# A change to a kernel

A Trainium2 kernel in Tile. Each change is traced through the code before it is run; then its result is given, and at the end why.

## The inputs

From the reference program:

~~~python
D_MODEL = 1024
BATCH = 1
SEQ = 256
DEPTH = 1
N_META = 16
GROUP_SIZE = 16
SSM_WIDTH = D_MODEL
N_GROUPS = SSM_WIDTH // GROUP_SIZE
STATE = 64
DT_MIN = 0.001
DT_MAX = 0.1
HEAD_DIM = 64
N_Q_HEADS = D_MODEL // HEAD_DIM
N_KV_HEADS = 2
GQA = N_Q_HEADS // N_KV_HEADS
Q_WIDTH = N_Q_HEADS * HEAD_DIM
KV_WIDTH = N_KV_HEADS * HEAD_DIM
WINDOW = 128
ATTN_BLOCK = 128
ROT_DIM = HEAD_DIM // 4
ROPE_THETA = 500000.0
IN_WIDTH = SSM_WIDTH + Q_WIDTH + 2 * KV_WIDTH + 2 * D_MODEL
N_EXPERTS = 32
TOP_K = 4
D_FF = D_MODEL
SWIGLU_LIMIT = 7.0
SWIGLU_ALPHA = 1.702
EXPERT_BLOCK = 128
RMS_EPS = 1e-5
NEG_INF = -1e30
kernel_name = "hybrid_s5_swa_moe_block"
~~~

The reference program's inputs, by name, type and shape:

~~~text
x: float32 [1, 256, 1024]
meta_tokens: float32 [16, 1024]
norm_mix: float32 [1, 1024]
w_in: float32 [1, 1024, 4352]
ssm_lam_re: float32 [1, 64, 64]
ssm_lam_im: float32 [1, 64, 64]
ssm_log_dt: float32 [1, 64]
ssm_b_re: float32 [1, 64, 64, 16]
ssm_b_im: float32 [1, 64, 64, 16]
ssm_c_re: float32 [1, 64, 16, 64]
ssm_c_im: float32 [1, 64, 16, 64]
ssm_d: float32 [1, 64, 16]
w_glu: float32 [1, 1024, 1024]
b_glu: float32 [1, 1024]
attn_sinks: float32 [1, 16]
w_br_ssm: float32 [1, 1024, 1024]
w_br_attn: float32 [1, 1024, 1024]
w_out: float32 [1, 1024, 1024]
norm_ffn: float32 [1, 1024]
w_router: float32 [1, 1024, 32]
b_router: float32 [1, 32]
w_gate_up: float32 [1, 32, 1024, 2048]
b_gate_up: float32 [1, 32, 2048]
w_down: float32 [1, 32, 1024, 1024]
b_down: float32 [1, 32, 1024]
norm_final: float32 [1024]
~~~

## The kernel

This version passes the check below. Parts that the changes do not touch are left out, as marked.

~~~python
import math
from contextlib import ExitStack
from itertools import chain
import numpy as np
import concourse.bass as bass
import concourse.tile as tile
from concourse import mybir
from concourse.bass import ds
from concourse._compat import with_exitstack
F32 = mybir.dt.float32
F32R = mybir.dt.float32r
BF = mybir.dt.bfloat16
I32 = mybir.dt.int32
U32 = mybir.dt.uint32
AF = mybir.ActivationFunctionType
OP = mybir.AluOpType
AX = mybir.AxisListType
D = 1024
NM = 16
NT = 256
L = NM + NT
E = 32
TS = 64
LIMIT = 7.0
ALPHA = 1.702
EPS = 1e-5
# ... lines 27 to 30 left out
BW = 8 * 2048
# ... lines 32 to 61 left out
class Ring:
    def __init__(self, eng):
        self.eng = eng
        self.todo, self.held, self.free, self.used = [], [], [], 0
    def add(self, parts):
        self.todo.append(parts)
    def slots(self, aps):
        new = [Slot(a) for a in aps]
        self.free += new
        self.pump()
        return new
    def pump(self):
        while self.free and len(self.held) < len(self.todo):
            sl = self.free.pop(0)
# ... lines 76 to 78 left out
    def get(self):
        sl = self.held[self.used]
        self.used += 1
        return sl.ap, sl
    def done(self, sl):
        if sl.keep:
            self.free.append(sl)
            self.pump()
    def retire(self, sl):
        sl.keep = False
        if sl in self.free:
            self.free.remove(sl)
    def idle(self, sl):
        return sl not in self.held[self.used:]
# ... lines 93 to 103 left out
def hybrid_block(ctx: ExitStack, tc: tile.TileContext, x, meta, norm_mix, w_in, lam_re, lam_im, log_dt,
                 b_re, b_im, c_re, c_im, d_skip, w_glu, b_glu, sinks, w_br_ssm, w_br_attn, w_out,
                 norm_ffn, w_router, b_router, w_gate_up, b_gate_up, w_down, b_down, norm_final,
                 consts, out, n_exp=E, dbg=None):
    nc = tc.nc
    ctx.enter_context(tc.manual_schedule())
    V, S, T, G = nc.vector, nc.scalar, nc.tensor, nc.gpsimd
    def pool(name, bufs=1, **kw):
# ... lines 112 to 115 left out
    def dump(name, t):
        if dbg is not None and name in dbg:
            nc.sync.dma_start(out=dbg[name], in_=t)
    _, cp = pool("consts")
    ctx.push(_)
    U_ = 2048
    NB = 5
    _, rp = pool("ring")
    ctx.push(_)
    r0 = Arena(rp, NB * U_, "r0")
    ring = Ring(nc.sync)
    _, dp = pool("scratch", space=bass.MemoryType.DRAM)
    ctx.push(_)
    ph, ps = pool("psum", space=bass.MemoryType.PSUM)
    def cols(src, c0, n=256):
# ... lines 131 to 135 left out
    for i in range(4):
        ring.add(cols(w_glu[0], 256 * i))
    for i in range(4):
        ring.add(cols(w_br_ssm[0], 256 * i))
    for i in range(4):
        parts = []
        for par in range(2):
            ap = w_br_attn[0][512 * par:512 * par + 512, 256 * i:256 * i + 256].rearrange("(c p) n -> p c n", p=64)
            parts.append((lambda t, par=par: t[64 * par:64 * par + 64].rearrange("p (k n) -> p k n", n=256), ap))
        ring.add(parts)
    for i in range(4):
        ring.add(cols(w_out[0], 256 * i))
    def gu_unit(e, k):
        return [(lambda t: t, w_gate_up[0, e, 128 * k:128 * k + 128, :])]
# ... lines 150 to 162 stand in the diff
    hS, pS = pool("state")
    hs, p_s = pool("ssm", side="right")
    warm = cp.tile([128, 1], F32, name="warm")
    G.memset(warm, 0.0)
    S.activation(warm, warm, AF.Exp)
    nhalf = cp.tile([128, 1], F32, name="nhalf")
    G.memset(nhalf, -0.5)
    xt = cp.tile([128, 2, D], F32, name="xt")
    xm = pS.tile([128, 8, 128], F32, tag="k0", name="xm").rearrange("p a b -> p (a b)")
    xs = x[0].rearrange("(t p) d -> p t d", p=128)
    nc.sync.dma_start(out=xt[:, 0], in_=xs[:, 0])
    nc.sync.dma_start(out=xm[:NM], in_=meta)
    nc.sync.dma_start(out=xt[:, 1], in_=xs[:, 1])
    ct = cp.tile([128, _CK], F32, name="ct")
    nc.sync.dma_start(out=ct, in_=consts[:, :_CK])
    rows = aA(8 * L, 128)
    for i, a in enumerate((norm_mix, d_skip.rearrange("l g h -> l (g h)"), norm_ffn, b_glu)):
        nc.sync.dma_start(out=rows[8 * i:8 * i + 8], in_=a.rearrange("l (k p) -> (l k) p", p=128))
    lamt = aA(8 * L + 128, 3, 128)[:32]
    G.dma_start(out=lamt[:, 0], in_=lam_re[0].rearrange("(j a) p -> j (a p)", a=2))
    G.dma_start(out=lamt[:, 1], in_=lam_im[0].rearrange("(j a) p -> j (a p)", a=2))
    ldt = p_s.tile([32, 2], F32, name="ldt")
    G.dma_start(out=ldt, in_=log_dt[0].rearrange("(j a) -> j a", a=2))
    cv, o = {}, 0
    for n, wd in _CONST:
        cv[n] = ct[:, o:o + wd] if o < _CK else None
# ... lines 189 to 195 stand in the diff
    for i, a in enumerate((b_re, b_im)):
        t = stf[:32, 2048 * i:2048 * i + 2048]
        nc.sync.dma_start(out=t, in_=a[0].rearrange("(j a) p h -> j (a p h)", a=2))
        raw.append(t)
    for i, a in enumerate((c_re, c_im)):
        t = stf[:32, 2048 * (i + 2):2048 * (i + 3)]
        for par in range(2):
# ... lines 203 to 209 stand in the diff
        r = cp.tile([128, 1], F32, tag="rstd", name="rstd", bufs=3)
        V.tensor_scalar(ms[:n], ms[:n], 1.0 / D, EPS, op0=OP.mult, op1=OP.add)
        G.tensor_tensor(r[:n], ms[:n], nhalf[:n], op=OP.pow)
        return r
    def bank(tag, name, bufs):
        return ps.tile([128, 512], F32, tag=tag, name=name, bufs=bufs)
    def mm_bank():
        return bank("mm", "pu", 2)
    def tr_bank():
        return bank("tr", "pt", 2)
    def bank2():
        return ps.tile([128, 2, 512], F32, tag="sc", name="sc", bufs=2)
    ssq = cp.tile([128, 4], F32, name="ssq")
# ... lines 223 to 233 left out
    pt = tr_bank()
# ... lines 235 to 237 left out
    nmix, dsk, nffn, bglu = (vecs[:, 8 * i:8 * i + 8] for i in range(4))
    V.tensor_scalar(bglu, bglu, 0.5, None, op0=OP.mult)
# ... lines 240 to 242 left out
    for k in range(8):
        pt = bank2()[:, 0] if k % 2 else mm_bank()
# ... lines 245 to 251 left out
    pt = tr_bank()
# ... lines 253 to 262 left out
    G.dma_start(out=snk, in_=bass.AP(tensor=sinks.tensor, offset=sinks.offset, ap=[[0, 128], [1, 16]]))
# ... lines 264 to 274 left out
    def unit():
        w, sl = ring.get()
        return w.rearrange("p (k n) -> p k n", n=256), sl
    def u_unit(i):
        w, sl = unit()
        for m2 in range(2):
            m = 2 * i + m2
            pu = mm_bank()
# ... lines 283 to 313 left out
        V.tensor_scalar(n, r, 1.4426950408889634, MAGIC, op0=OP.mult, op1=OP.add)
        V.tensor_scalar(n, n, MAGIC, None, op0=OP.subtract)
# ... lines 316 to 320 left out
        V.tensor_scalar(n, n, 127.0, 8388608.0, op0=OP.add, op1=OP.mult)
        V.tensor_copy(ni, n)
        V.scalar_tensor_tensor(dst, q, 1.0, ni.bitcast(F32), op0=OP.add, op1=OP.mult)
# ... lines 324 to 331 left out
    V.tensor_scalar(n_, n_, MAGIC, None, op0=OP.subtract)
    for c in (-6.28125, -1.9350051879882812e-3, -3.0199159819e-7):
        V.scalar_tensor_tensor(th, n_, c, th, op0=OP.mult, op1=OP.add)
    V.tensor_scalar(th, th, 0.5, None, op0=OP.mult)
    t2, sn, cs = tmp("t2"), tmp("sn"), tmp("cs")
    V.tensor_tensor(t2, th, th, op=OP.mult)
    def poly(q, cf):
        V.tensor_scalar(q, t2, cf[0], None, op0=OP.mult)
# ... lines 340 to 343 left out
    V.scalar_tensor_tensor(sn, sn, 1.0, th, op0=OP.add, op1=OP.mult)
    poly(cs, [(-1.0) ** i / fc(2 * i) for i in range(7, 0, -1)])
    V.tensor_scalar(cs, cs, 1.0, None, op0=OP.add)
# ... lines 347 to 350 left out
    V.scalar_tensor_tensor(q_, sn, 2.0, cs, op0=OP.mult, op1=OP.mult)
# ... lines 352 to 356 left out
        V.tensor_tensor(dr, ar, br, op=OP.mult)
        V.tensor_tensor(t1, ai, bi, op=OP.mult)
        V.tensor_tensor(di, ar, bi, op=OP.mult)
        V.tensor_tensor(dr, dr, t1, op=OP.subtract)
        V.tensor_tensor(t2, ai, br, op=OP.mult)
        V.tensor_tensor(di, di, t2, op=OP.add)
# ... lines 363 to 369 left out
    V.tensor_scalar(nr, ar, 1.0, None, op0=OP.subtract)
    V.tensor_tensor(den, lam[:, 0], lam[:, 0], op=OP.mult)
    V.tensor_tensor(q_, lam[:, 1], lam[:, 1], op=OP.mult)
    V.tensor_tensor(den, den, q_, op=OP.add)
# ... lines 374 to 376 left out
    V.tensor_tensor(fr, fr, q_, op=OP.add)
    V.tensor_tensor(fr, fr, den, op=OP.mult)
    V.tensor_tensor(fi, ai, lam[:, 0], op=OP.mult)
    V.tensor_tensor(q_, nr, lam[:, 1], op=OP.mult)
    V.tensor_tensor(fi, fi, q_, op=OP.subtract)
    V.tensor_tensor(fi, fi, den, op=OP.mult)
# ... lines 383 to 387 left out
    def state_weights(ch):
# ... lines 389 to 392 left out
        pa = lambda ri: pw[:, ri, 0:8, js].rearrange("p k j -> p j k")[:, :, :, None].to_broadcast([128, 4, 8, 16])
# ... lines 394 to 399 left out
    V.tensor_tensor(t1, bct[2], bc16(ar), op=OP.mult)
    V.tensor_tensor(t2_, bct[3], bc16(ai), op=OP.mult)
    V.tensor_tensor(cc[:, 0, 1], t1, t2_, op=OP.subtract)
    V.tensor_tensor(t1, bct[2], bc16(ai), op=OP.mult)
    V.tensor_tensor(t2_, bct[3], bc16(ar), op=OP.mult)
# ... lines 405 to 422 left out
    w, sl = unit()
    kvT = aA(8 * L + 768, 2, L)
    for j in range(2):
        pu = mm_bank()
# ... lines 427 to 430 left out
    for j, dst in ((0, kt), (1, vt)):
        pt = mm_bank()
# ... lines 433 to 438 left out
    for j in range(32):
        c0 = 32 * (j % 4)
        for ri in range(2):
            T.matmul(pk[c0:c0 + 32, j // 4], bd[:, ri, j], cw[:, j, ri, 0],
                     start=(ri == 0), stop=(ri == 1), tile_position=(0, c0))
    for q in range(4):
        s = slice(32 * q, 32 * q + 32)
        V.tensor_tensor(k0[s, :, s], pk[s], cv["k0m"][s][:, None, :].to_broadcast([32, 8, 32]), op=OP.mult)
    def turned(ch):
        wb = WB.pop(ch)
        wbT = p_s.tile([128, 2, 4, 128], F32, tag="wbT", name="wbT", bufs=2)
        for ri in range(2):
            pt = ps.tile([128, 4, 128], F32, tag="tr", name="pt", bufs=2)
            for j in range(4):
                T.transpose(pt[:, j], wb[:, ri, j].rearrange("p k h -> p (k h)"), ident)
            S.activation(wbT[:, ri], pt, AF.Copy)
# ... lines 455 to 460 stand in the diff
            wbT[ch + 1] = turned(ch + 1)
        w = wbT.pop(ch)
        for j2 in range(2):
            pu = bank2()
            for j in (2 * j2, 2 * j2 + 1):
                for ri in range(2):
                    for par in range(2):
                        g = 2 * (4 * ch + j) + par
                        T.matmul(pu[64 * par:64 * par + 64, j % 2, NJ * ri:NJ * ri + NJ],
                                 w[:, ri, j, 64 * par:64 * par + 64],
                                 U[g // 16][:, g % 16], start=True, stop=True, tile_position=(0, 64 * par))
            j0 = 4 * ch + 2 * j2
# ... lines 473 to 478 stand in the diff
    V.tensor_scalar(a1[:, 1], pw[:, 1, 8], -1.0, None, op0=OP.mult)
    a8 = pS.tile([128, 32], F32, name="a8")
    V.tensor_copy(a8, pw[:, 0, 8])
    close(hs)
    hb, pB = pool("late", side="right")
    aB = Arena(pB, BW, "aB")
    ta, tb = aB(8192, 2, 32, 4), aB(8448, 2, 32, 4)
    rt = aB(8704, 4, 16, 8)
    def rotate(v, n, i, nh):
        c = rope[:n, i, 0][:, None, :].to_broadcast([n, nh, 8])
        s = rope[:n, i, 1][:, None, :].to_broadcast([n, nh, 8])
        x1, x2 = v[:, :, 0:8], v[:, :, 8:16]
        r = [rt[:n, a, :nh] for a in range(4)]
        for dst, a, b, op in ((r[0], x1, c, OP.mult), (r[1], x2, s, OP.mult), (r[2], x2, c, OP.mult),
                              (r[3], x1, s, OP.mult), (x1, r[0], r[1], OP.subtract), (x2, r[2], r[3], OP.add)):
            V.tensor_tensor(dst, a, b, op=op)
            yield
    def recur(b0, b1, side):
        for b in range(b0, b1):
            prev, cur = st[:, :, :, 4 * b - 4:4 * b], st[:, :, :, 4 * b:4 * b + 4]
            V.tensor_tensor(ta, prev, a8[:, None, :, None].to_broadcast([128, 2, 32, 4]), op=OP.mult)
            V.tensor_tensor(tb, prev, a1[:, :, :, None].to_broadcast([128, 2, 32, 4]), op=OP.mult)
            V.tensor_tensor(cur, cur, ta, op=OP.add)
            next(side, None)
            V.tensor_tensor(cur, cur, tb[:, ::-1], op=OP.add)
            next(side, None)
        for _ in side:
# ... lines 506 to 514 stand in the diff
    G.dma_start(out=wr, in_=w_router[0].rearrange("(k p) e -> p k e", p=128))
    k_rope = chain(*(rotate(kt[:n, i].rearrange("p (h f) -> p h f", f=64), n, i, 2) for i, n, c in spans))
    recur(1, 20, k_rope)
    for i in range(4):
        w, sl = unit()
        for t, n, c in spans[:2]:
            pu = mm_bank()
            for k in range(8):
                T.matmul(pu[:, :256], hnT[:, k, c:c + n], w[:, k], start=(k == 0), stop=(k == 7))
            S.activation(qt[:, t].rearrange("p (c a f) -> p c a f", c=8, a=2)[:, 4 * (i % 2):4 * (i % 2) + 4, i // 2],
                         pu[:, :256].rearrange("p (c f) -> p c f", f=64), AF.Copy)
        ring.done(sl)
# ... lines 527 to 531 left out
    def gate_steps(i0, i1):
        for i in range(i0, i1):
            w, sl = unit()
            for m2 in range(2):
                pu = mm_bank()
# ... lines 537 to 542 left out
    for _ in gate_steps(0, 4):
# ... lines 544 to 549 left out
    G.tensor_scalar(snk8, snk, 8.0, None, op0=OP.mult)
    kT = aB(15360, 2, L)
    G.memset(kT[64:, 0], 0.0)
    G.memset(kT[:64, 1], 0.0)
    pt = tr_bank()
    for i, n, c in ((1, 128, 0), (0, 128, 128), (2, NM, 256)):
        T.transpose(pt[:, c:c + n], kt[:n, i], ident[:n, :n])
    for par in range(2):
        S.activation(kT[64 * par:64 * par + 64, par], pt[64 * par:64 * par + 64, :L], AF.Copy)
    qT = aB(6144, 2, 8, 128)
    for i in range(2):
        for h in range(2):
            pt = tr_bank().rearrange("p (c n) -> p c n", c=4)
# ... lines 563 to 581 stand in the diff
        for mm in (m, m + 1):
            p = py[:, mm - m, :NT].rearrange("p (t i) -> p t i", t=2)
            T.matmul(p[:, 1], k0[:, mm], uT[:, mm, 1, PADJ + 8:], start=True, stop=False, skip_group_check=True)
# ... lines 585 to 590 left out
        yv = aB(8192 + 256 * (m % 4), 2, NT)
        g1 = aB(9216 + 256 * (m % 4), 2, NT)
# ... lines 593 to 606 left out
        for x_ in late:
            next(x_, None)
        late.append(gelu())
        next(late[-1])
    for _ in late[-1]:
        pass
    dump("zT", zT)
    close(hS)
# ... lines 615 to 621 stand in the diff
    steps = [(i, hg, par, c2) for i in (1, 0) for hg in range(2) for par in range(2) for c2 in range(2)]
    st_ = {}
    PT = [aB(8192 + 1536 * par, 4, 3, 128) for par in range(2)]
    def span(i):
        o0 = 128 if i == 0 else 0
        return o0, L - o0, ((1, 2) if i == 0 else (0, 1, 2))
    def scores(n):
        i, hg, par, c2 = steps[n]
        o0, nk, _ = span(i)
# ... lines 631 to 636 left out
    def maxima(n):
        i, hg, par, c2 = steps[n]
        o0, nk, _ = span(i)
# ... lines 640 to 645 left out
    def exps(n):
        o0, nk, _ = span(steps[n][0])
        sc, pe, sm = st_[n]
        pv = pe.rearrange("p c k n -> p c (k n)")
        for c in range(2):
            S.activation(pv[:, c, o0:L], sc[:, c, :nk], AF.Exp, bias=sm[:, 2, c:c + 1], scale=0.125,
                         accum_out=sm[:, 3, c:c + 1])
        S.activation(sm[:, 1], sm[:, 1], AF.Exp, scale=0.125)
    def normalise(n):
        o0 = span(steps[n][0])[0]
        _, pe, sm = st_[n]
# ... lines 657 to 661 left out
    def transposes(n):
        i, hg, par, c2 = steps[n]
        o0, _, kks = span(i)
        pe = st_.pop(n)[1]
        for c in range(2):
            pt = tr_bank()
# ... lines 668 to 675 left out
        for kk in kks:
# ... lines 677 to 682 left out
    wt, pus, act = {}, {}, {}
# ... lines 684 to 689 left out
    class Block:
        def __init__(self, kind, m):
            self.kind, self.m, self.i, self.h = kind, m, m // 2, m % 2
        def hi(self):
            w, sl = take((self.kind, self.i), self.h)
# ... lines 695 to 709 left out
        def mm(self):
            if self.kind == "out":
                if self.h == 0:
                    pus[self.i] = bank2()
                pu = pus[self.i]
# ... lines 715 to 735 left out
        def e1(self):
# ... lines 737 to 739 left out
            elif self.kind == "glu":
                self.x = pa.tile([128, NT], F32, tag="sg", name="sg", bufs=2)
                S.activation(self.x, self.pu, AF.Tanh, scale=0.25, bias=bglu[:, m:m + 1])
        def e2(self):
# ... lines 744 to 746 left out
            elif self.kind == "ssm":
                V.scalar_tensor_tensor(mT[:, m], gt[:, m], 1.0, self.pu, op0=OP.add, op1=OP.mult)
            elif self.kind == "attn":
                mx = pa.tile([128, NT], F32, tag="sg", name="mx", bufs=2)
                V.scalar_tensor_tensor(mx, gt[:, 8 + m], 1.0, self.pu, op0=OP.add, op1=OP.mult)
                V.scalar_tensor_tensor(mT[:, m], mT[:, m], 0.25, mx, op0=OP.mult, op1=OP.add)
# ... lines 753 to 766 stand in the diff
                V.tensor_tensor(lo[:, self.m], self.x, hi[:, self.m].bitcast(F32), op=OP.subtract)
        def turn_out(self):
            if self.kind == "out" and self.h:
# ... lines 770 to 782 stand in the diff
    cuts = {}
    for q in range(4):
        cuts.setdefault(q // 2, []).append(("n", 2 * q, hnT[:, 2 * q:2 * q + 2, NM:]))
# ... lines 786 to 794 stand in the diff
    blocks[1].hi()
    ring.slots([aB(12288, U_)])
    for n in range(B + 2):
        at = lambda d: blocks[n + d] if 0 <= n + d < B else None
# ... lines 799 to 818 left out
        for nm, k, src in cuts.get(n, []):
            V.tensor_tensor(act[nm][1][:, k:k + 2], src, act[nm][0][:, k:k + 2].bitcast(F32), op=OP.subtract)
# ... lines 821 to 827 left out
        if 0 <= n - 1 < N:
            transposes(n - 1)
        if at(-1):
# ... lines 831 to 851 stand in the diff
    V.tensor_scalar(ms, ms, 1.0 / D, EPS, op0=OP.mult, op1=OP.add)
    G.tensor_tensor(rs2, ms, nhalf.to_broadcast([128, 2]), op=OP.pow)
    lg = pa.tile([128, 2, E], F32, name="lg")
# ... lines 855 to 862 stand in the diff
        V.max(m8[:, t], lg[:, t])
    for t in range(2):
        V.max_index(i8[:, t], m8[:, t], lg[:, t])
# ... lines 866 to 872 stand in the diff
                        f8[:, t, 0:4, None].to_broadcast([128, 4, E]), op=OP.is_equal)
    for t in range(2):
        V.tensor_reduce(sel[:, t], oh[:, t].rearrange("p r e -> p e r"), axis=AX.X, op=OP.add)
    pl = tr_bank()
    T.matmul(pl[:, :E], cv["tri"], sel[:, 0], start=True, stop=True)
    T.matmul(pl[:, E:2 * E], cv["ones"], sel[:, 0], start=True, stop=False)
    T.matmul(pl[:, E:2 * E], cv["tri"], sel[:, 1], start=False, stop=True)
# ... lines 880 to 928 stand in the diff
                lhs = xk(k)
            else:
                lhs, rhs, fin = selr, b3, None
            for c, p_ in ((0, pg), (D, pu)):
                for hf in range(2):
                    T.matmul(p_[64 * hf:64 * hf + 64], lhs, rhs[:, c + 512 * hf:c + 512 * hf + 512],
                             start=(k == -1), stop=(k == 7), tile_position=(0, 64 * hf), skip_group_check=True)
            if fin:
                fin()
            if mid:
                mid(k)
        g = pm.tile([128, 512], F32, tag="gs", name="gs", bufs=2)
        s = pm.tile([128, 512], F32, tag="sgm", name="sgm", bufs=1)
        V.tensor_scalar(g, pg, LIMIT, None, op0=OP.min)
        S.activation(s, g, AF.Sigmoid, scale=ALPHA)
        V.tensor_tensor(g, g, s, op=OP.mult)
        V.tensor_scalar(s, pu, LIMIT, -LIMIT, op0=OP.min, op1=OP.max)
# ... lines 946 to 968 stand in the diff
                hf = 1 - pp if odd else pp
                T.matmul(py[64 * pp:64 * pp + 64], lhs, rhs[:, 512 * hf:512 * hf + 512],
# ... lines 971 to 1054 stand in the diff
            with tc.If(ce > TS):
                col = pm.tile([128, 4], F32, name="col")
                for t in range(2):
                    V.tensor_copy(col[:, t:t + 1], slot[:, t, ds(ei, 1)])
                    V.tensor_copy(col[:, 2 + t:3 + t], gate[:, t, ds(ei, 1)])
# ... lines 1060 to 1098 stand in the diff
_INS = ["x", "meta_tokens", "norm_mix", "w_in", "ssm_lam_re", "ssm_lam_im", "ssm_log_dt", "ssm_b_re", "ssm_b_im",
        "ssm_c_re", "ssm_c_im", "ssm_d", "w_glu", "b_glu", "attn_sinks", "w_br_ssm", "w_br_attn", "w_out",
        "norm_ffn", "w_router", "b_router", "w_gate_up", "b_gate_up", "w_down", "b_down", "norm_final"]
_OUTS = [((1, 256, 1024), "float32")]
def kernel(**inputs):
    import concourse.bacc as _bacc
    import concourse.tile as _tile
    from concourse.bass_utils import run_bass_kernel_spmd as _run
    nc = _bacc.Bacc("TRN2", target_bir_lowering=False, num_devices=1)
    arrays, args = {}, []
    for name in _INS + ["consts"]:
# ... lines 1110 to 1112 left out
        args.append(nc.dram_tensor(f"in_{name}_dram", a.shape, mybir.dt.from_np(a.dtype), kind="ExternalInput").ap())
    for i, (shape, dtype) in enumerate(_OUTS):
        dt = mybir.dt.from_np(np.dtype(dtype))
        args.append(nc.dram_tensor(f"out_{i}_dram", shape, dt, kind="ExternalOutput").ap())
# ... lines 1117 to 1120 left out
~~~

## The check

Each version is built for the chip and then run in the instruction-level simulator with its race detector on. The run must end, and the outputs must be finite and agree with the reference within bounds. A version can fail by a data race, a semaphore race, a deadlock, NaN or inf, wrong values, a read of memory that it has not written, or a refusal by the build. The simulator fills memory that was never written with NaN and refuses most reads of bytes that still belong to an earlier tile. Tile gives a tile its slot at its first write; tiles of one tag take their slots in the order in which the code first writes them, while other ready work may be reordered; a deadlock over slots is found when the kernel is built.

## Change 1, to the kernel above

~~~diff
--- before.py
+++ after.py
@@ -150,13 +150,17 @@
     def dn_unit(e, q):
         ap = w_down[0, e, 256 * q:256 * q + 256, :].rearrange("(c p) n -> p c n", p=128)
         return [(lambda t: t.rearrange("p (c n) -> p c n", c=2), ap)]
+    def dn_half(e, c):
+        return [(lambda t: t[:, :D], w_down[0, e, 128 * c:128 * c + 128, :])]
     for e in range(n_exp + 1):
         if e < n_exp:
             for k in range(8):
                 ring.add(gu_unit(e, k))
         if e:
-            for q in range(4):
+            for q in range(3 if e == n_exp else 4):
                 ring.add(dn_unit(e - 1, q))
+    for c in (6, 7):
+        ring.add(dn_half(n_exp - 1, c))
     _, pA = pool("mixer")
     ctx.push(_)
     aA = Arena(pA, AW, "aA")
@@ -189,7 +193,7 @@
         o += wd
     ident = cv["ident"]
     rope = cv["rope"].rearrange("p (t c f) -> p t c f", t=3, c=2)
-    ring.slots([r0(U_ * i, U_) for i in range(2)])
+    r0_slots = ring.slots([r0(U_ * i, U_) for i in range(2)])
     st = pS.tile([128, 2, 32, NJ], F32, name="st")
     stf = st.rearrange("p a b j -> p (a b j)")
     raw = []
@@ -203,7 +207,7 @@
             nc.sync.dma_start(out=t.rearrange("j (h a p) -> j h a p", h=16, a=2)[:, :, par],
                               in_=a[0].rearrange("(j a) h p -> j a h p", a=2)[:, par])
         raw.append(t)
-    ring.slots([r0(U_ * i, U_) for i in range(2, NB)])
+    r0_slots += ring.slots([r0(U_ * i, U_) for i in range(2, NB)])
     cw = pS.tile([128, 32, 2, 2, 32], F32, name="cw")
     cwf = cw.rearrange("p a b c d -> p (a b c d)")
     def rstd_of(ms, n):
@@ -455,6 +459,23 @@
         if ch + WBN < 8:
             WB[ch + WBN] = state_weights(ch + WBN)
         return wbT
+    bf = aA(8 * L + 768, 768)
+    bp = aA(8 * L + 1536, 1152).bitcast(BF).rearrange("p (c n) -> p c n", c=3)
+    b3 = cp.tile([96, 3 * D], BF, name="b3")
+    sel3 = cp.tile([96, E], BF, name="sel3")
+    bd3 = [dp.tile([3, E, n], BF, name=f"b3d{n}") for n in (2 * D, D)]
+    nc.sync.dma_start(out=bf[:, :512], in_=b_gate_up[0].rearrange("e (q n) -> (e q) n", q=4))
+    nc.sync.dma_start(out=bf[:, 512:], in_=b_down[0].rearrange("e (q n) -> (e q) n", q=4))
+    def bias_parts(q):
+        S.activation(sel3[32 * q:32 * q + 32], ident[:E, :E], AF.Copy)
+        S.activation(bp[:, q], bf, AF.Copy)
+        if q < 2:
+            V.tensor_tensor(bf, bf, bp[:, q], op=OP.subtract)
+            return
+        for d, c0, n in ((bd3[0], 0, 512), (bd3[1], 512, 256)):
+            nc.sync.dma_start(out=d.rearrange("c e (q n) -> (e q) c n", q=4), in_=bp[:, :, c0:c0 + n])
+        for d, c0, n in ((bd3[0], 0, 2 * D), (bd3[1], 2 * D, D)):
+            nc.sync.dma_start(out=b3[:, c0:c0 + n], in_=d.rearrange("c e n -> (c e) n"))
     wbT = {0: turned(0)}
     for ch in range(8):
         if ch < 7:
@@ -473,6 +494,8 @@
             S.activation(st[:, :, j0:j0 + 2], pu[:, :, :2 * NJ].rearrange("p j (r t) -> p r j t", r=2), AF.Copy)
         if ch == 1:
             load_U(3)
+        if ch > 4:
+            bias_parts(ch - 5)
     dump("s0", st)
     a1 = pS.tile([128, 2, 32], F32, name="a1")
     V.tensor_copy(a1[:, 0], pw[:, 1, 8])
@@ -506,9 +529,6 @@
             pass
     mk = aB(11264, 416)
     G.dma_start(out=mk, in_=consts[:, _CK:])
-    bf = aB(12288, 768)
-    G.dma_start(out=bf[:, :512], in_=b_gate_up[0].rearrange("e (q n) -> (e q) n", q=4))
-    G.dma_start(out=bf[:, 512:], in_=b_down[0].rearrange("e (q n) -> (e q) n", q=4))
     brt = cp.tile([128, E], F32, name="brt")
     G.dma_start(out=brt, in_=bass.AP(tensor=b_router.tensor, offset=b_router.offset, ap=[[0, 128], [1, E]]))
     wr = cp.tile([128, 8, E], F32, name="wr")
@@ -563,19 +583,6 @@
             for c in range(4):
                 T.transpose(pt[:, c], qt[:, i, 128 * (4 * h + c):128 * (4 * h + c) + 128], ident)
             S.activation(qT[:, i, 4 * h:4 * h + 4], pt, AF.Copy)
-    b3 = cp.tile([96, 3 * D], BF, name="b3")
-    sel3 = cp.tile([96, E], BF, name="sel3")
-    bp = aB(13056, 1152).bitcast(BF).rearrange("p (c n) -> p c n", c=3)
-    bd3 = [dp.tile([3, E, n], BF, name=f"b3d{n}") for n in (2 * D, D)]
-    for q in range(3):
-        S.activation(sel3[32 * q:32 * q + 32], ident[:E, :E], AF.Copy)
-        S.activation(bp[:, q], bf, AF.Copy)
-        if q < 2:
-            V.tensor_tensor(bf, bf, bp[:, q], op=OP.subtract)
-    for d, c0, n in ((bd3[0], 0, 512), (bd3[1], 512, 256)):
-        nc.sync.dma_start(out=d.rearrange("c e (q n) -> (e q) c n", q=4), in_=bp[:, :, c0:c0 + n])
-    for d, c0, n in ((bd3[0], 0, 2 * D), (bd3[1], 2 * D, D)):
-        nc.sync.dma_start(out=b3[:, c0:c0 + n], in_=d.rearrange("c e n -> (c e) n"))
     late = []
     for m in range(0, 8, 2):
         py = bank2()
@@ -615,7 +622,8 @@
     _, pK = pool("kept")
     ctx.push(_)
     ha, pa = pool("attn")
-    PE = [pa.tile([128, 2, 3, 128], F32, name=f"pe{i}") for i in range(2)]
+    late_ = pK.tile([128, U_], F32, name="late_")
+    PE = [late_[:, 768 * i:768 * i + 768].rearrange("p (c k n) -> p c k n", c=2, k=3) for i in range(2)]
     for t in PE:
         G.memset(t[:, :, 2, NM:], 0.0)
     aT = aA(8 * L + 768, 8, NT)
@@ -753,14 +761,15 @@
                 self.x = mT[:, m]
             elif self.kind == "out" and self.h:
                 cs_ = slice(256 * self.i, 256 * self.i + 256)
-                V.scalar_tensor_tensor(acc[:, :, cs_], pus[self.i][:, :, :256], 0.5, xt[:, :, cs_], op0=OP.mult, op1=OP.add)
+                V.scalar_tensor_tensor(xt[:, :, cs_], pus[self.i][:, :, :256], 0.5, xt[:, :, cs_], op0=OP.mult, op1=OP.add)
         def e3(self):
             if self.kind in ("glu", "attn"):
                 S.activation(act[{"glu": "s", "attn": "m"}[self.kind]][0][:, self.m], self.x, AF.Copy)
             elif self.kind == "out" and self.h:
                 cs_ = slice(256 * self.i, 256 * self.i + 256)
                 for t in range(2):
-                    S.activation(hn[:, t, cs_], acc[:, t, cs_], AF.Square, accum_out=sqp[:, t, self.i:self.i + 1])
+                    sq = pa.tile([128, NT], F32, tag="sg", name="sq", bufs=2)
+                    S.activation(sq, xt[:, t, cs_], AF.Square, accum_out=sqp[:, t, self.i:self.i + 1])
         def e4(self):
             if self.kind in ("glu", "attn"):
                 hi, lo = act[{"glu": "s", "attn": "m"}[self.kind]]
@@ -770,13 +779,13 @@
                 for k in (2 * self.i, 2 * self.i + 1):
                     pt = tr_bank()
                     for t in range(2):
-                        T.transpose(pt[:, 128 * t:128 * t + 128], acc[:, t, 128 * k:128 * k + 128], ident)
-                    S.activation(hT[:, k], pt[:, :NT], AF.Copy, scale=nffn[:, k:k + 1])
+                        T.transpose(pt[:, 128 * t:128 * t + 128], xt[:, t, 128 * k:128 * k + 128], ident)
+                    S.activation(hT[:, k % 2], pt[:, :NT], AF.Copy, scale=nffn[:, k:k + 1])
         def logits(self):
             if self.kind == "out" and self.h:
                 for k in (2 * self.i, 2 * self.i + 1):
                     for t in range(2):
-                        T.matmul(pl[t][:, :E], hT[:, k, 128 * t:128 * t + 128], wr[:, k], start=(k == 0), stop=(k == 7))
+                        T.matmul(pl[t][:, :E], hT[:, k % 2, 128 * t:128 * t + 128], wr[:, k], start=(k == 0), stop=(k == 7))
     blocks = ([Block("plain" if m < 2 else "gate", m) for m in range(8)]
               + [Block(kind, m) for kind in ("glu", "ssm", "attn", "out") for m in range(8)])
     B = len(blocks)
@@ -786,9 +795,7 @@
         cuts.setdefault(4 + q // 2, []).append(("z", 2 * q, zT[:, 2 * q:2 * q + 2]))
         cuts.setdefault(19 + q // 2, []).append(("a", 2 * q, aT[:, 2 * q:2 * q + 2]))
     names = {0: "n", 4: "z", 8: "s", 19: "a", 24: "m"}
-    acc = xt
-    hn = aA(0, 2, D)
-    hT = aB(0, 8, NT)
+    hT = aA(8 * L, 2, NT)
     sqp = pa.tile([128, 2, 4], F32, name="sqp")
     N = len(steps)
     blocks[0].hi()
@@ -831,21 +838,30 @@
             at(-1).turn_out()
         if at(-2):
             at(-2).logits()
+        if n == 8:
+            s_acc = ring.slots([aA(0, U_)])[0]
         if n == 17:
             dump("aT", aT)
+            s_y = ring.slots([late_])[0]
             ring.slots([aB(14336, U_), aB(4096, U_), aB(8192, U_), aB(10240, U_)])
         if n == 22:
             ring.slots([aA(8 * L + 768, U_)])
+        if n == 24:
+            ring.slots([aB(0, U_)])
         if n == 32:
             pl = [mm_bank(), mm_bank()]
         if n == 33:
             ring.slots([aB(2048, U_), aB(6144, U_)] + [pK.tile([128, U_], F32, tag="act", name="ws", bufs=4) for _ in range(2)])
-        if n == B:
-            ring.slots([pK.tile([128, U_], F32, tag="act", name="ws", bufs=4) for _ in range(2)])
+    xw = pK.tile([128, U_], F32, tag="act", name="xw", bufs=4)
+    xes = [xw[:, 1024 * i:1024 * i + 1024].rearrange("p (k n) -> p k n", k=8) for i in range(2)]
+    ring.retire(s_acc)
+    ring.retire(s_y)
+    acc = aA(0, 2, D)
+    ys = [late_[:, 1024 * i:1024 * i + 1024].rearrange("p (h n) -> p h n", h=2) for i in range(2)]
     gate = cp.tile([128, 2, E], F32, name="gate")
     sel = cp.tile([128, 2, E], F32, name="sel")
     slot = cp.tile([128, 2, E], F32, name="slot")
-    dump("h2", acc)
+    dump("h2", xt)
     ms = pa.tile([128, 2], F32, name="ms")
     rs2 = cp.tile([128, 2], F32, name="rs2")
     V.tensor_reduce(ms, sqp, axis=AX.X, op=OP.add)
@@ -855,8 +871,8 @@
     m8 = pa.tile([128, 2, 8], F32, name="m8")
     i8 = pa.tile([128, 2, 8], U32, name="i8")
     f8 = pa.tile([128, 2, 8], F32, name="f8")
-    sx = pa.tile([128, 2, 6], F32, name="sx")
-    oh = pa.tile([128, 2, 4, E], F32, name="oh")
+    sx = cp.tile([128, 2, 6], F32, name="sx")
+    oh = cp.tile([128, 2, 4, E], F32, name="oh")
     for t in range(2):
         V.scalar_tensor_tensor(lg[:, t], pl[t][:, :E], rs2[:, t:t + 1], brt, op0=OP.mult, op1=OP.add)
     for t in range(2):
@@ -866,7 +882,6 @@
     V.tensor_copy(f8, i8)
     V.tensor_scalar(sx[:, :, 4], m8[:, :, 0], -1.0, None, op0=OP.mult)
     for t in range(2):
-        S.activation(hn[:, t], acc[:, t], AF.Copy, scale=rs2[:, t:t + 1])
         S.activation(sx[:, t, 0:4], m8[:, t, 0:4], AF.Exp, bias=sx[:, t, 4:5], accum_out=sx[:, t, 5:6])
     for t in range(2):
         V.tensor_tensor(oh[:, t], cv["iota32"][:, None, :].to_broadcast([128, 4, E]),
@@ -880,49 +895,51 @@
     plv = pl[:, :2 * E].rearrange("p (t e) -> p t e", t=2)
     V.scalar_tensor_tensor(slot, plv, 1.0, sel, op0=OP.add, op1=OP.mult)
     V.tensor_scalar(slot, slot, 1.0, None, op0=OP.subtract)
-    V.reciprocal(sx[:, :, 5], sx[:, :, 5])
-    V.tensor_tensor(sx[:, :, 0:4], sx[:, :, 0:4], sx[:, :, 5, None].to_broadcast([128, 2, 4]), op=OP.mult)
-    for t in range(2):
-        V.tensor_tensor(oh[:, t], oh[:, t], sx[:, t, 0:4, None].to_broadcast([128, 4, E]), op=OP.mult)
-        V.tensor_reduce(gate[:, t], oh[:, t].rearrange("p r e -> p e r"), axis=AX.X, op=OP.add)
-    dump("gate", gate)
+    def gates():
+        V.reciprocal(sx[:, :, 5], sx[:, :, 5])
+        V.tensor_tensor(sx[:, :, 0:4], sx[:, :, 0:4], sx[:, :, 5, None].to_broadcast([128, 2, 4]), op=OP.mult)
+        for t in range(2):
+            V.tensor_tensor(oh[:, t], oh[:, t], sx[:, t, 0:4, None].to_broadcast([128, 4, E]), op=OP.mult)
+        for t in range(2):
+            V.tensor_reduce(gate[:, t], oh[:, t].rearrange("p r e -> p e r"), axis=AX.X, op=OP.add)
+        dump("gate", gate)
     dump("slot", slot)
     close(ha)
     close(ph)
     hm, pm = pool("moe")
     hp2, pq = pool("psum2", space=bass.MemoryType.PSUM)
-    xes = [aB(1024 * i, 8, 2 * TS) for i in range(2)]
-    def one_hot(dst, slotcol, base):
+    def bank(tag, name):
+        return pq.tile([128, 512], F32, tag=tag, name=name, bufs=2)
+    def one_hot(dst, col, scale):
         for t in range(2):
-            V.tensor_scalar(dst[:, t], cv["iota64"], float(base), slotcol(t), op0=OP.add, op1=OP.is_equal)
+            V.tensor_scalar(dst[:, t], cv["iota64"], col(t), scale(t), op0=OP.is_equal, op1=OP.mult)
+    rs_col = lambda t: rs2[:, t:t + 1]
     def gather(xe, oh, n):
-        for k in range(0, 8, 2):
-            pg = pq.tile([128, 2, 256], F32, tag="t", name="pg", bufs=2)
-            for kk in range(2):
+        w = 512 // n
+        for k0_ in range(0, 8, w):
+            pg = bank("t", "pg").rearrange("p (k n) -> p k n", k=w)
+            for k in range(k0_, k0_ + w):
                 for t in range(2):
-                    T.matmul(pg[:, kk, :n], hn[:, t, 128 * (k + kk):128 * (k + kk) + 128], oh[:, t],
-                             start=(t == 0), stop=(t == 1))
-            for kk in range(2):
-                S.activation(xe[:, k + kk, :n], pg[:, kk, :n], AF.Copy, scale=nffn[:, k + kk:k + kk + 1])
+                    T.matmul(pg[:, k - k0_], xt[:, t, 128 * k:128 * k + 128], oh[:, t], start=(t == 0), stop=(t == 1))
+                if k % 2 and k < k0_ + w - 1:
+                    yield
+            V.tensor_tensor(xe[:, k0_:k0_ + w], pg, nffn[:, k0_:k0_ + w, None].to_broadcast([128, w, n]), op=OP.mult)
             yield
-    def gates_T(gT, oh_a, oh_b, gc_a, gc_b):
+    def gates_T(gT, a, ga, b=None, gb=None):
         og = pm.tile([128, 2, 3, TS], F32, tag="og", name="og")
-        for t in range(2):
-            if oh_b is None:
-                V.tensor_scalar(og[:, t], oh_a[:, t][:, None, :].to_broadcast([128, 3, TS]), gc_a(t), None, op0=OP.mult)
-                V.memset(og[:, t, 1], 0.0)
-            else:
-                V.tensor_scalar(og[:, t, 0], oh_a[:, t], gc_a(t), None, op0=OP.mult)
-                V.tensor_scalar(og[:, t, 1], oh_b[:, t], gc_b(t), None, op0=OP.mult)
-                V.tensor_scalar(og[:, t, 2], oh_a[:, t], gc_a(t), None, op0=OP.mult)
-        pt = pq.tile([128, 2, 2, 128], F32, tag="t", name="pt", bufs=2)
+        one_hot(og[:, :, 0], a, ga)
+        one_hot(og[:, :, 2], a, ga)
+        if b is None:
+            V.memset(og[:, :, 1], 0.0)
+        else:
+            one_hot(og[:, :, 1], b, gb)
+        pt = bank("t", "pt").rearrange("p (h t n) -> p h t n", h=2, t=2)
         for hf in range(2):
             for t in range(2):
                 T.transpose(pt[:, hf, t], og[:, t].rearrange("p a s -> p (a s)")[:, 64 * hf:64 * hf + 128], ident)
         S.activation(gT, pt, AF.Copy)
-    def gate_up(xk, wk, selr, mid=None, evac=None):
-        pg = pq.tile([128, 512], F32, tag="g", name="pgt", bufs=2)
-        pu = pq.tile([128, 512], F32, tag="u", name="pup", bufs=2)
+    def gate_up(xk, wk, selr, mid=None):
+        pg, pu = bank("g", "pgt"), bank("u", "pup")
         for k in range(-1, 8):
             if k >= 0:
                 rhs, fin = wk(k)
@@ -946,23 +963,19 @@
         V.scalar_tensor_tensor(g, s, 1.0, g, op0=OP.add, op1=OP.mult)
         return g
     def hid_T(hid):
-        pt = pq.tile([128, 4, 128], F32, tag="t", name="pt", bufs=2)
+        pt = bank("t", "pt").rearrange("p (q n) -> p q n", q=4)
         for q in range(4):
             T.transpose(pt[:, q], hid[:, 128 * q:128 * q + 128], ident)
         hT_ = pm.tile([128, 4, 128], F32, tag="hT", name="hT", bufs=2)
         S.activation(hT_, pt, AF.Copy)
         return hT_
-    def down(hT_, wq, selr, y, odd):
-        py = pq.tile([128, 512], F32, tag="y", name="py", bufs=2)
+    def down(hT_, wc, selr, y, odd):
+        py = bank("y", "py")
         for c in range(-1, 8):
             fin = None
             if c >= 0:
-                if c % 2 == 0:
-                    w, f_ = wq(c // 2)
-                    w = w.rearrange("p (c n) -> p c n", c=2)
-                else:
-                    fin = f_
-                lhs, rhs = hT_[:, c % 4, 64 * (c // 4):64 * (c // 4) + 64], w[:, c % 2]
+                rhs, fin = wc(c)
+                lhs = hT_[:, c % 4, 64 * (c // 4):64 * (c // 4) + 64]
             else:
                 lhs, rhs = selr, b3[:, 2 * D:]
             for pp in range(2):
@@ -971,84 +984,128 @@
                          start=(c == -1), stop=(c == 7), tile_position=(0, 64 * pp), skip_group_check=True)
             if fin:
                 fin()
-        for pp in range(2):
-            hf = 1 - pp if odd else pp
-            r = slice(64 * pp, 64 * pp + 64)
-            S.activation(y[r, hf], py[r], AF.Copy)
-    def combine(gT, y):
-        for hf in range(2):
-            for t in range(2):
-                pc = pq.tile([128, 512], F32, tag="y", name="pc", bufs=2)
+        S.activation(y[:64, odd], py[:64], AF.Copy)
+        V.tensor_copy(y[64:, 1 - odd], py[64:])
+    started = []
+    def combine(gT, y, then=None):
+        for t in range(2):
+            for hf in range(2):
+                pc = bank("y", "pc")
                 T.matmul(pc, gT[:, hf, t], y[:, hf], start=True, stop=True)
-                a = acc[:, t, 512 * hf:512 * hf + 512]
-                V.tensor_tensor(a, a, pc, op=OP.add)
+                cs_ = slice(512 * hf, 512 * hf + 512)
+                V.tensor_tensor(acc[:, t, cs_], (acc if started else xt)[:, t, cs_], pc, op=OP.add)
+                if then:
+                    then(t, hf)
+        started.append(1)
     XE, GT, HID, Y = {}, {}, {}, {}
     selrow = lambda e: sel3[:, e:e + 1].to_broadcast([96, TS])
+    slot_col = lambda e: (lambda t: slot[:, t, e:e + 1])
+    gate_col = lambda e: (lambda t: gate[:, t, e:e + 1])
+    def gates_of(e0, n):
+        gT = pm.tile([128, 2, 2, 128], F32, tag="gT", name="gT", bufs=3)
+        gates_T(gT, *((slot_col(e0), gate_col(e0), slot_col(e0 + 1), gate_col(e0 + 1))[:2 * n]))
+        GT[e0] = gT
     def group(e0, n):
-        oh = pm.tile([128, 2, 2, TS], F32, tag="oh4", name="oh4", bufs=1)
-        for j in range(n):
-            one_hot(oh[:, :, j], lambda t, e=e0 + j: slot[:, t, e:e + 1], 0)
+        oh4 = pm.tile([128, 2, 2, TS], F32, tag="oh4", name="oh4", bufs=1)
         xe = xes[(e0 // 2) % 2]
         for j in range(n):
             XE[e0 + j] = xe[:, :, TS * j:TS * j + TS]
-        yield from gather(xe, oh[:, :, :n].rearrange("p t j s -> p t (j s)"), n * TS)
-        for j in range(0, n, 2):
-            e = e0 + j
-            gT = pm.tile([128, 2, 2, 128], F32, tag="gT", name="gT", bufs=4)
-            gc = lambda e: (lambda t: gate[:, t, e:e + 1])
-            gates_T(gT, oh[:, :, j], oh[:, :, j + 1] if j + 1 < n else None, gc(e), gc(e + 1))
-            GT[e] = gT
-            yield
+            one_hot(oh4[:, :, j], slot_col(e0 + j), rs_col)
+        yield from gather(xe[:, :, :n * TS], oh4[:, :, :n].rearrange("p t j s -> p t (j s)"), n * TS)
+        gates_of(e0, n)
+        yield
+    def first_group(n):
+        oh4 = pm.tile([128, 2, 2, TS], F32, tag="oh4", name="oh4", bufs=1)
+        for j in range(n):
+            XE[j] = xes[0][:, :, TS * j:TS * j + TS]
+            one_hot(oh4[:, :, j], slot_col(j), rs_col)
+            yield from gather(XE[j], oh4[:, :, j], TS)
+            if j == 0:
+                yield "first"
+                gates()
+        gates_of(0, n)
+        yield
     def ring_w(_):
         w, sl = ring.get()
         return w, lambda: ring.done(sl)
-    groups, e0 = {}, 0
-    while e0 < n_exp:
-        n = min(2, n_exp - e0)
-        groups[e0] = n
-        e0 += n
-    for _ in group(0, groups[0]):
+    def ring_d(last):
+        cur = {}
+        def wc(c):
+            if c % 2 == 0 or (last and c == 7):
+                cur["w"], cur["s"] = ring.get()
+            half = c % 2 if not (last and c == 7) else 0
+            fin = (lambda sl=cur["s"]: ring.done(sl)) if c % 2 or (last and c == 6) else None
+            return cur["w"][:, D * half:D * half + D], fin
+        return wc
+    groups = {e: min(2, n_exp - e) for e in range(0, n_exp, 2)}
+    pend = first_group(groups[0])
+    while next(pend) != "first":
         pass
-    pend = None
+    ov = out[0].rearrange("(t p) d -> p t d", p=128)
+    ssf = cp.tile([128, 2, 2], F32, name="ssf")
+    cnt = cp.tile([128, E], I32, name="cnt")
+    cmax = cp.tile([128, 1], F32, name="cmax")
+    imax = cp.tile([128, 1], I32, name="imax")
+    more = None
     for e in range(n_exp + 1):
         f = e - 1
         if e < n_exp:
-            nxt = [g for g in groups if g > e]
-            if nxt and pend is None and nxt[0] - e <= 1:
-                pend = group(nxt[0], groups[nxt[0]])
+            if e + 1 in groups:
+                pend = group(e + 1, groups[e + 1])
             def mid(k):
                 if k == 2 and f >= 0:
                     HID[f] = hid_T(HID[f])
                 if k == 4 and e >= 3 and e % 2:
                     combine(GT.pop(e - 3), Y.pop(e - 3))
-                if k in (0, 3, 5, 6, 7) and pend is not None:
+                if k in (0, 3, 5, 6, 7):
                     next(pend, None)
             HID[e] = gate_up(lambda k: XE[e][:, k], ring_w, selrow(e), mid)
+            if e == 0:
+                for _ in pend:
+                    pass
         else:
             HID[f] = hid_T(HID[f])
         if f >= 0:
             if f % 2 == 0:
-                Y[f] = pm.tile([128, 2, 512], F32, tag="ys", name="ys", bufs=2)
+                assert ring.idle(s_y) or f
+                Y[f] = ys[f // 2 % 2]
                 if f == n_exp - 1:
                     V.memset(Y[f], 0.0)
-            down(HID.pop(f), ring_w, selrow(f), Y[f - f % 2], f % 2)
-            if pend is not None and e < n_exp and e + 1 in groups:
-                for _ in pend:
-                    pass
-                pend = None
+            down(HID.pop(f), ring_d(f == n_exp - 1), selrow(f), Y[f - f % 2], f % 2)
+            for _ in pend if e % 2 else ():
+                pass
+        if e == min(n_exp, 8):
+            pl = bank("t", "pl")
+            T.matmul(pl[:, :E], cv["ones"], sel[:, 0], start=True, stop=False)
+            T.matmul(pl[:, :E], cv["ones"], sel[:, 1], start=False, stop=True)
+            V.tensor_copy(cnt, pl[:, :E])
+            V.tensor_reduce(cmax, pl[:, :E], axis=AX.X, op=OP.max)
+            V.tensor_copy(imax, cmax)
+            more = nc.values_load(imax[0:1, 0:1], min_val=0, max_val=NT)
+    spare = [sl.ap for sl in ring.free if sl not in r0_slots]
+    nfr = spare[0][0:1, :D]
+    nc.sync.dma_start(out=nfr, in_=norm_final.rearrange("(o d) -> o d", o=1))
+    def nf_banks():
+        nf = [bank("g", "nf"), bank("g", "nf")]
+        for hf in range(2):
+            T.matmul(nf[hf], cv["ones"][0:1], nfr[:, 512 * hf:512 * hf + 512], start=True, stop=True)
+        return nf
+    def final(nf, t, hf):
+        sq = pm.tile([128, 512], F32, tag="gs", name="sq", bufs=2)
+        S.activation(sq, acc[:, t, 512 * hf:512 * hf + 512], AF.Square, scale=1.0 / 32, accum_out=ssf[:, t, hf:hf + 1])
+        if hf == 0:
+            return
+        r = cp.tile([128, 1], F32, tag="rstd", name="rstd", bufs=3)
+        V.tensor_scalar(ssf[:, t, 0:1], ssf[:, t, 0:1], EPS, ssf[:, t, 1:2], op0=OP.add, op1=OP.add)
+        G.tensor_tensor(r, ssf[:, t, 0:1], nhalf, op=OP.pow)
+        for h in range(2):
+            o = spare[1 + t][:, 512 * h:512 * h + 512]
+            V.scalar_tensor_tensor(o, acc[:, t, 512 * h:512 * h + 512], r, nf[h], op0=OP.mult, op1=OP.mult)
+            nc.sync.dma_start(out=ov[:, t, 512 * h:512 * h + 512], in_=o)
+    nf = nf_banks()
     for e in sorted(GT):
-        combine(GT.pop(e), Y.pop(e))
+        combine(GT.pop(e), Y.pop(e), lambda t, hf: final(nf, t, hf))
     dump("acc", acc)
-    cnt = pm.tile([128, E], I32, name="cnt")
-    cmax = pm.tile([128, 1], F32, name="cmax")
-    imax = pm.tile([128, 1], I32, name="imax")
-    pl = pq.tile([128, 512], F32, tag="t", name="pl", bufs=2)
-    T.matmul(pl[:, :E], cv["ones"], sel[:, 0], start=True, stop=False)
-    T.matmul(pl[:, :E], cv["ones"], sel[:, 1], start=False, stop=True)
-    V.tensor_copy(cnt, pl[:, :E])
-    V.tensor_reduce(cmax, pl[:, :E], axis=AX.X, op=OP.max)
-    V.tensor_copy(imax, cmax)
-    more = nc.values_load(imax[0:1, 0:1], min_val=0, max_val=NT)
     with tc.If(more > TS):
         with tc.For_i(0, E, 1) as ei:
             ce = nc.values_load(cnt[0:1, ds(ei, 1)], min_val=0, max_val=NT)
@@ -1060,39 +1117,33 @@
                 srow = pm.tile([96, TS], BF, name="srow")
                 V.tensor_copy(srow, sel3[:, ds(ei, 1)].to_broadcast([96, TS]))
                 for b in range(1, NT // TS):
-                    oh = pm.tile([128, 2, 2, TS], F32, tag="oh4", name="oh4", bufs=1)[:, :, 0]
-                    one_hot(oh, lambda t: col[:, t:t + 1], b * TS)
-                    xe = xes[0]
-                    for _ in gather(xe, oh, TS):
+                    V.tensor_scalar(col[:, 0:2], col[:, 0:2], float(TS), None, op0=OP.subtract)
+                    s_col, g_col = (lambda t: col[:, t:t + 1]), (lambda t: col[:, 2 + t:3 + t])
+                    oh4 = pm.tile([128, 2, 2, TS], F32, tag="oh4", name="oh4", bufs=1)[:, :, 0]
+                    one_hot(oh4, s_col, rs_col)
+                    xe = xes[0][:, :, :TS]
+                    for _ in gather(xe, oh4, TS):
                         pass
                     def wk(k):
                         w = r0(U_ * (k % NB), U_)
                         nc.sync.dma_start(out=w, in_=w_gate_up[0, ds(ei, 1), 128 * k:128 * k + 128, :].rearrange(
                             "a p n -> p (a n)"))
                         return w, None
-                    def wq(q):
-                        w = r0(U_ * (q % NB), U_)
-                        nc.sync.dma_start(out=w.rearrange("p (c n) -> p c n", c=2),
-                                          in_=w_down[0, ds(ei, 1), 256 * q:256 * q + 256, :].rearrange(
-                                              "a (c p) n -> p (a c) n", p=128))
+                    def wc(c):
+                        w = r0(U_ * (c % NB), D)
+                        nc.sync.dma_start(out=w, in_=w_down[0, ds(ei, 1), 128 * c:128 * c + 128, :].rearrange(
+                            "a p n -> p (a n)"))
                         return w, None
-                    gT = pm.tile([128, 2, 2, 128], F32, tag="gT", name="gT", bufs=4)
-                    gates_T(gT, oh, None, lambda t: col[:, 2 + t:3 + t], None)
-                    hid = gate_up(lambda k: xe[:, k, :TS], wk, srow)
-                    y = pm.tile([128, 2, 512], F32, tag="ys", name="ys", bufs=2)
-                    V.memset(y, 0.0)
-                    down(hid_T(hid), wq, srow, y, 0)
-                    combine(gT, y)
-    nf = r0(0, D)
-    S.dma_start(out=nf, in_=bass.AP(tensor=norm_final.tensor, offset=norm_final.offset, ap=[[0, 128], [1, D]]))
-    ov = out[0].rearrange("(t p) d -> p t d", p=128)
-    ssf = pm.tile([128, 2], F32, name="ssf")
-    for t in range(2):
-        sq = r0(U_ * (t + 1), D)
-        S.activation(sq, acc[:, t], AF.Square, accum_out=ssf[:, t:t + 1])
-        r = rstd_of(ssf[:, t:t + 1], 128)
-        V.scalar_tensor_tensor(sq, acc[:, t], r, nf, op0=OP.mult, op1=OP.mult)
-        nc.sync.dma_start(out=ov[:, t], in_=sq)
+                    gT = pm.tile([128, 2, 2, 128], F32, tag="gT", name="gT", bufs=3)
+                    gates_T(gT, s_col, g_col)
+                    hid = gate_up(lambda k: xe[:, k], wk, srow)
+                    V.memset(ys[0], 0.0)
+                    down(hid_T(hid), wc, srow, ys[0], 0)
+                    combine(gT, ys[0])
+        nf = nf_banks()
+        for t in range(2):
+            for hf in range(2):
+                final(nf, t, hf)
     close(hp2)
     close(hm)
     close(hb)
~~~

### Trace

1. Hunks in order.
- a. `dn_half`: the last expert's down weights become 3 units and two half units.
- b. `r0_slots` collects the five `r0` slots.
- c. The bias split moves into `bias_parts`; `bf` = `aA(8L+768, 768)`, `bp` = `aA(8L+1536, 1152)`; called at `ch` 5, 6, 7.
- d. `PE` becomes a view of `late_` in `pK`.
- e. The "out" blocks write `xt` in place; `sq` uses tag "sg"; `hT` becomes 2 deep at `aA(8L)`.
- f. New ring slots `aA(0)` at n=8, `late_` at n=17, `aB(0)` at n=24; `xw` takes tag "act"; `s_acc` and `s_y` are retired; `acc` = `aA(0)`, `ys` in `late_`.
- g. `hn` is removed, `gates()` is deferred, `sx` and `oh` move to `cp`.
- h. New `one_hot`, `gather`, `gates_T`, `down`, `combine`, `ring_d`, `first_group`; counts move to e=8.
- i. `spare`, `nf_banks`, `final`; the overflow branch is reworked.

2. Ring counts. For e = n_exp the ring adds 3 units and two halves. `ring_d(True)` calls `get` at c = 0, 2, 4, 6, 7: five entries. At c=6 `half` = 0 and at c=7 `half` = 0, matching `t[:, :D]`. `done` fires at c = 1, 3, 5, 6, 7. Counts agree.

3. `bf` and `bp`. With L = 272, `bf` covers 2944 to 3712 and `bp` 3712 to 4864. `kvT = aA(8 * L + 768, 2, L)` covers 2944 to 3488. Does the `bf` load destroy `kvT` early? Its transposes into `kt` and `vt` (line 431) precede the new DMA in program order, so the DMA is a tracked write-after-read on `aA`. The placements of `kt`, `vt` and `qt` are left out. Both `bf` DMAs are fp32 to fp32, so the sync queue is legal; the Trainium skill, "DMA: Bandwidth & Descriptors", reserves casts and accumulation for GpSimd. `bias_parts` runs q = 0, 1, 2 in order and only q=2 issues the DRAM round trip.

4. `hT`. It covers 2176 to 2688, below `aT` at 2944. In trip n, `at(-1).turn_out()` comes before `at(-2).logits()`. Only odd "out" blocks act. Block 33 turns at n=34 and is read at n=35; at n=35 `at(-1)` is block 34, with h=0, which writes nothing. Block 35 turns at n=36. Two entries are enough.

5. New ring slots. Can a weight load land on live data? `aB(0, U_)` ends at 2048, where the existing slot `aB(2048)` starts. `late_` joins at n=17; N = 16, so the last `transposes(n - 1)` runs at n=16 and `PE` is dead. placeholder

6. Does a retired slot still hold an unconsumed unit when it is overwritten? For `late_`, `assert ring.idle(s_y) or f` tests this at the first `ys` write. For `s_acc` no assert exists, so the queue is counted. Slots at n=17: five `r0`, `aB(12288)`, `aA(0)`, `late_`, four more: 12. By retirement: plus 1 (n=22), 1 (n=24), 4 (n=33): 18. After the block loop all mixer units are consumed, so each slot holds one of the first 18 expert entries, indices 0 to 17. The order is gu0 (0 to 7), gu1 (8 to 15), dn0 (16 to 19), gu2 (20 to 27), dn1 (28 to 31). The first `acc` write is `combine` at e=3, k=4, after index 31 is consumed. `acc` is safe with a wide margin. For `s_y` the first write comes after `down` of f=0 has consumed up to index 19, and the assert needs an index below 16. Indices 14 to 17 go to the n=33 slots or to slots freed last; the consumption times are left out, so the assert is not settled here.

7. Tag "act", `bufs=4`. Before: two "ws" tiles at n=33 and two at n=B. After: two at n=33 and `xw`. One allocation fewer. `xw` is first written in `gather`, after its predecessor's readers, so no new slot cycle.

8. `gather`. For n=64, w=8: `pg` is [128, 8, 64], one bank. Each k is a closed group (`start` at t=0, `stop` at t=1) before the next begins. The Trainium skill, "PSUM — Partial Sum Buffer", says a first matmul clears bits and not data, so finished columns survive. Groups are never interleaved, since yields fall between them. For n=128, w=4: two banks of [4, 128]. The evacuation has one PSUM input. The scale `rs2` enters through `one_hot`, so `xt` times `rs2` equals the old `hn`.

9. Tag "t" across yields. `pg` stays open over a yield while `hid_T` takes a "t" tile at k=2. At e=1 with `group(2, 2)`: mid(0) opens `pg` A; mid(2) takes `pt` B, released by its copy; mid(3) evacuates A; mid(5) opens C; mid(6) evacuates C; mid(7) runs `gates_of`. Never more than two live. At e=0, `first_group` after "first": mid(0) runs `gates()` and opens `pg`, later steps finish it, and the drain loop runs `gates_of(0, n)`. `gate` is written before that read. PSUM: four tags × 2 banks = 8.

10. `gT` with `bufs=3`. GT[0] at e=0, GT[2] at e=1, `combine` of GT[0] at e=3, k=4, GT[4] at e=3, k=7. At most two live. `ys[0]` holds f = 0, 1, is combined at e=3, and is rewritten by f=4 in e=5. `ys[1]` is combined at e=5, k=4 and rewritten at e=7.

11. `down` evacuation. ScalarE reads `py[:64]` and VectorE reads `py[64:]`, different quadrants of one bank, which that PSUM page allows. With odd=0 the rows go to halves 0 and 1; with odd=1 to halves 1 and 0, equal to the old `hf`. `og` is [a, b, a]: window hf=0 is (a, b), hf=1 is (b, a), matching `y`.

12. `combine`. The first call reads `xt` and writes all four quarters of `acc` before `started` is set. `xt` stays intact for later gathers.

13. `spare`. At the end 16 live slots are free, 11 outside `r0`, so indices 0 to 2 exist. `nfr` is loaded before `nf_banks`, a K=1 fp32 matmul. `final` scales by 1/32, so squares sum to the mean over 1024; `EPS` and the second half are added before `pow`. `ssf[:, t, hf]` is written by `accum_out` before each read. Only GT[30] remains, so `final` runs once per quarter; the overflow branch repeats it after its own `combine`, with `col` lowered by 64 per block, equal to the old `b * TS` shift in effect for matching slots.

14. Weighing. No printed line yields a certain fault. The riskiest new access is the `acc` write over the retired slot `aA(0)`, closed by `ring.retire(s_acc)` and the count in step 6. Open points are the `s_y` assert, SBUF space and unseen `aA` placements, mostly build refusals. The forecast is a pass.

Verdict before the run: it passes the check (chance of passing: 66 in 100).

### Result

The version passed the check.

## Why change 1 passed

A near version deadlocked:

~~~text
DeadlockException: Deadlock detected!
Tile pgt_7055 (needed by I-6986, BassTileLoopBlock from kernel.py::1107) is waiting for a slot of tag 'g' of pool 'psum2' (bufs=2); all of that tag's slots are held by nf_6947, nf_6948.
If the tiles on a line above must be live at the same time, raise bufs= for their tag or give some of them another tag.
  line 1164, in kernel: with _tile.TileContext(nc) as tc:
~~~

From that version to this one:

~~~diff
--- before.py
+++ after.py
@@ -1086,8 +1086,10 @@
     nfr = spare[0][0:1, :D]
     nc.sync.dma_start(out=nfr, in_=norm_final.rearrange("(o d) -> o d", o=1))
-    nf = [bank("g", "nf"), bank("g", "nf")]
-    for hf in range(2):
-        T.matmul(nf[hf], cv["ones"][0:1], nfr[:, 512 * hf:512 * hf + 512], start=True, stop=True)
-    def final(t, hf):
+    def nf_banks():
+        nf = [bank("g", "nf"), bank("g", "nf")]
+        for hf in range(2):
+            T.matmul(nf[hf], cv["ones"][0:1], nfr[:, 512 * hf:512 * hf + 512], start=True, stop=True)
+        return nf
+    def final(nf, t, hf):
         sq = pm.tile([128, 512], F32, tag="gs", name="sq", bufs=2)
         S.activation(sq, acc[:, t, 512 * hf:512 * hf + 512], AF.Square, scale=1.0 / 32, accum_out=ssf[:, t, hf:hf + 1])
@@ -1101,6 +1103,7 @@
             V.scalar_tensor_tensor(o, acc[:, t, 512 * h:512 * h + 512], r, nf[h], op0=OP.mult, op1=OP.mult)
             nc.sync.dma_start(out=ov[:, t, 512 * h:512 * h + 512], in_=o)
+    nf = nf_banks()
     for e in sorted(GT):
-        combine(GT.pop(e), Y.pop(e), final)
+        combine(GT.pop(e), Y.pop(e), lambda t, hf: final(nf, t, hf))
     dump("acc", acc)
     with tc.If(more > TS):
@@ -1138,7 +1141,8 @@
                     down(hid_T(hid), wc, srow, ys[0], 0)
                     combine(gT, ys[0])
+        nf = nf_banks()
         for t in range(2):
             for hf in range(2):
-                final(t, hf)
+                final(nf, t, hf)
     close(hp2)
     close(hm)
~~~

The tightest place is PSUM tag "g" of pool `psum2`. `bank` gives it `bufs=2`, and the tags "t", "g", "u" and "y" already fill all 8 banks. The two `nf` tiles take both "g" slots, and `gate_up` needs one for `pgt`.

The deciding rule is Tile's release rule, and the message fits it: a tile keeps its slot until its last access is done.

In the near version one pair, `nf = [bank("g", "nf"), bank("g", "nf")]`, was written before `with tc.If(more > TS):`. It was read again by `final(t, hf)` after the `For_i` loop. The loop needed `pgt`, `pgt` needed a slot, and the slots waited for readers behind the loop. The message names this: `pgt_7055`, needed by the loop block `I-6986`, waits on `nf_6947, nf_6948`. The build finds this cycle whatever the value of `more`.

Here the first pair has its last reader in `lambda t, hf: final(nf, t, hf)`, ahead of the `If`. The second `nf = nf_banks()` stands after the loop and rebuilds the pair from `nfr`, so both slots are free for `pgt` inside the loop.

The earlier kernel kept `nf` in SBUF (`r0(0, D)`), outside this tag. The result does not show whether the overflow branch executed, and the chip was not run.

The trace in hindsight. The pass was forecast without checking the deciding place. Step 13 named `nf_banks` but never counted tag "g" across the loop, and step 14 ranked the `acc` write as riskiest. Steps 6 (for `s_acc` only), 7 and 10 dealt with real but lesser risks.

Step 9 is false in "the drain loop runs `gates_of(0, n)`". With w=8, `gather` yields 4 times, taken by mid(0), (3), (5) and (6). mid(7) then runs `gates_of`, and the drain runs nothing.

Steps 3, 5, 6, 7 and 13 rested on left-out lines, and step 5 guessed `hnT`. The result settles the `s_y` assert, the SBUF space and, for this simulator run, the `aA` placements.

To carry over. When a change puts a long-lived tile on a tag that a loop body also allocates from, count that tag's tiles written before the loop and read after it against `bufs`. If they fill every slot and their readers must stay behind the loop, the build deadlocks; one cure is to allocate them again after the loop, and the message names two others: raise `bufs=` for their tag or give some of them another tag.
